# A change to a kernel

A Trainium2 kernel in raw Bass. Each change is traced through the code before it is run; then its result is given, and at the end why.

## The inputs

From the reference program:

~~~python
D_MODEL = 1024
BATCH = 1
SEQ = 512
DEPTH = 1
HG_HEADS = 4
HG_KDIM = 128
HG_VDIM = 128
HG_WIDTH = HG_HEADS * HG_KDIM
HG_CHUNK = 64
ATT_GROUPS = ((128, 1), (512, 4), (2048, 16))
ATT_HEADS_PER_GROUP = 4
ATT_HEAD_DIM = 128
N_ATT_HEADS = ATT_HEADS_PER_GROUP * len(ATT_GROUPS)
ATT_QKV_WIDTH = N_ATT_HEADS * ATT_HEAD_DIM
ATT_WIDTH = ATT_HEADS_PER_GROUP * ATT_HEAD_DIM
ATT_BLOCK = 128
ALIBI_MAX = 8.0
COL_WIDTHS = (HG_WIDTH, HG_WIDTH, HG_HEADS * HG_VDIM, HG_HEADS * HG_VDIM,
              ATT_QKV_WIDTH, ATT_QKV_WIDTH, ATT_QKV_WIDTH, D_MODEL, D_MODEL)
IN_COLS = sum(COL_WIDTHS)
D_FF = 2816
CONV_W = 3
N_MOD = 6
EPS = 1e-6
kernel_name = "hybrid_hgrn2_dilated_attn_convffn_adaln"
_drawn_inputs = setup_inputs
def setup_inputs(seed: int = 0) -> dict:
    key = jax.random.key(seed)
    ks = jax.random.split(key, 18)
    nrm = jax.random.normal
    f32 = jnp.float32
    D = D_MODEL
    return {
        "x": nrm(ks[0], (BATCH, SEQ, D), f32),
        "c": nrm(ks[1], (BATCH, D), f32),
        "w_ada": nrm(ks[2], (DEPTH, D, N_MOD * D), f32) * (0.5 * D ** -0.5),
        "b_ada": nrm(ks[3], (DEPTH, N_MOD * D), f32) * 0.01,
        "g_norm_mix": 1.0 + 0.02 * nrm(ks[4], (DEPTH, D), f32),
        "w_in": nrm(ks[5], (DEPTH, D, IN_COLS), f32) * D ** -0.5,
        "lb_logits": 0.1 * nrm(ks[6], (DEPTH + 1, HG_WIDTH), f32),
        "g_hg_norm": 1.0 + 0.02 * nrm(ks[7], (DEPTH, HG_HEADS, HG_VDIM), f32),
        "w_branch_a": nrm(ks[8], (DEPTH, HG_HEADS * HG_VDIM, D), f32) * (HG_HEADS * HG_VDIM) ** -0.5,
        "w_branch_b": nrm(ks[9], (DEPTH, ATT_WIDTH, D), f32) * ATT_WIDTH ** -0.5,
        "w_out": nrm(ks[10], (DEPTH, D, D), f32) * D ** -0.5,
        "g_norm_ffn": 1.0 + 0.02 * nrm(ks[11], (DEPTH, D), f32),
        "w_up": nrm(ks[12], (DEPTH, D, 2 * D_FF), f32) * D ** -0.5,
        "conv_w": nrm(ks[13], (DEPTH, CONV_W, D_FF), f32) * CONV_W ** -0.5,
        "conv_b": 0.01 * nrm(ks[14], (DEPTH, D_FF), f32),
        "w_down": nrm(ks[15], (DEPTH, D_FF, D), f32) * D_FF ** -0.5,
        "g_final": 1.0 + 0.02 * nrm(ks[16], (D,), f32),
    }
def setup_inputs(seed=0):
    import zlib
    import numpy as np
    out = dict(_drawn_inputs(seed))
    spreads = {}
    factors = {'b_ada': 3.143,
     'g_norm_mix': 4.412,
     'lb_logits': 8.0,
     'g_hg_norm': 7.074,
     'g_norm_ffn': 13.767,
     'conv_b': 39.059,
     'g_final': 8.287}
    for name, (base, spread) in spreads.items():
        noise = np.random.default_rng([zlib.crc32(name.encode()), seed]).standard_normal(out[name].shape)
        drawn = base * np.exp(spread * noise) if base else spread * noise
        out[name] = __import__('jax').numpy.asarray(drawn.astype(out[name].dtype))
    for name, factor in factors.items():
        out[name] = (out[name] * factor).astype(out[name].dtype)
    return out
~~~

## The kernel

This version passes the check below. Parts that the changes do not touch are left out, as marked.

~~~python
from contextlib import ExitStack
import numpy as np
import concourse.bass as bass
from concourse import mybir
F32 = mybir.dt.float32
F32R = mybir.dt.float32r
I8 = mybir.dt.int8
ALU = mybir.AluOpType
ACT = mybir.ActivationFunctionType
AX_X = mybir.AxisListType.X
P = 128
D = 1024
S = 512
KT = D // P
TT = S // P
# ... lines 16 to 23 left out
D_FF = 2816
FT = D_FF // P
EPS = 1e-6
# ... lines 27 to 35 left out
U_A = U_GB + 4
U_B = U_A + 2
# ... lines 38 to 44 stand in the diff
LEVELS = 7
SLOT_DIAG = 4
SLOT_DIAG_SUM = 5
SLOT_LEVEL = 6
SLOT_HVT = 6
SLOT_KDT, SLOT_UPD, SLOT_O, SLOT_SS = 13, 14, 15, 16
# ... lines 51 to 57 stand in the diff
    _n = MOD_FIRST + sum(len(v) for v in MOD_UNITS.values())
    MOD_UNITS[_u] = tuple(range(_n, _n + (2 if _u in MOD_TWICE else 1)))
# ... lines 60 to 65 left out
def plan_banks():
    uses, table, turn = [0] * 8, {}, {"gemm": 0, "small": 0, "rows": 0, "start": 0, "mod1": 0, "fourth": 0, "zero": 0, "one": 0, "turn": 0, "out": 0}
# ... lines 68 to 73 left out
        table[name] = (b, uses[b])
# ... lines 75 to 92 left out
    for half in range(2):
        for j in range(KT // 2):
            use(("xT2", half, j), "turn")
    base = list(uses)
# ... lines 97 to 104 stand in the diff
        p, what = divmod(u - U_PAIR, 3)
        return 4 if what == 2 and pair(p)[2] == 1 else 2
    if U_A <= u < U_OUT:
        return 4
    return 2 if u < U_OUT else 0
# ... lines 110 to 144 left out
BANKS = plan_banks()
# ... lines 146 to 153 left out
def layer_kernel(nc, x, c, w_ada, b_ada, g_norm_mix, w_in, lb_logits, g_hg_norm, w_branch_a, w_branch_b, w_out,
                 g_norm_ffn, w_up, conv_w, conv_b, w_down, g_final, out):
    with ExitStack() as ctx:
        BASE = 16512
        def at(name, kb, shape, dt=F32):
            return nc.alloc_sbuf_tensor_at(name, shape, dt, offset=BASE + int(kb * KB))
# ... lines 160 to 171 left out
        part = at("part", 96, [P, 2, 512])
# ... lines 173 to 210 left out
        sgb = at("sgb", 16, [P, KT, S])
        m_hi = at("m_hi", 90, [P, KT, S], F32R)
# ... lines 213 to 228 stand in the diff
        part2 = [at(f"part2_{i}", kb, [P, 256]) for i, kb in enumerate((78, 81.5, 85, 88.5))]
        B_ADA, G_MIX, G_FFN, G_HG, LB, N_VEC = 0, 48, 56, 64, 68, 76
        off = 200.0
        def small(name, cols, rows=P, dt=F32):
# ... lines 233 to 259 left out
        ssq = small("ssq", 12)
        ssp = small("ssp", 16)
# ... lines 262 to 271 left out
        bank = [ctx.enter_context(nc.psum_tensor(f"bank{i}", [P, 512], F32)) for i in range(8)]
        def sem(name):
            return ctx.enter_context(nc.semaphore(name))
        full = [sem(f"bank_full{b}") for b in range(8)]
        free = [sem(f"bank_free{b}") for b in range(8)]
        raw_in = [sem(f"raw_in{i}") for i in range(2)]
        hi_done = sem("hi_done")
# ... lines 279 to 290 stand in the diff
        mod1_done = sem("mod1_done")
        mod2_done = sem("mod2_done")
        part_chain = [sem("part_chain0"), sem("part_chain1")]
        gf_in = sem("gf_in")
# ... lines 295 to 301 left out
        sq_done = sem("sq_done")
        rstd_done = sem("rstd_done")
        xn_done = [sem("xn_act"), sem("xn_dve")]
# ... lines 305 to 311 stand in the diff
        ssq_done = sem("ssq_done")
# ... lines 313 to 325 left out
        mfull_done, mhi_done, mlo_done = sem("mfull_done"), sem("mhi_done"), sem("mlo_done")
# ... lines 327 to 334 stand in the diff
        x2_done, y_done, out_done = sem("x2_done"), sem("y_done"), sem("out_done")
        def claim(eng, name):
            b, n = BANKS[name]
            if n:
                eng.wait_ge(free[b], n)
            return bank[b]
        def filled(ins, name):
            ins.then_inc(full[BANKS[name][0]], 1)
        def ready(eng, name):
            b, n = BANKS[name]
            eng.wait_ge(full[b], n + 1)
            return bank[b]
        def release(ins, name):
            ins.then_inc(free[BANKS[name][0]], 1)
# ... lines 349 to 354 stand in the diff
        def h2_part(half, k):
# ... lines 356 to 358 left out
        def h2_low_count(half, k):
            return sum(h2_low_engine(half, j) == h2_low_engine(half, k) for j in range(k + 1))
        def h2_low_wait(eng, half, k):
            eng.wait_ge(h2_lo_done[half][h2_low_engine(half, k)], h2_low_count(half, k))
# ... lines 363 to 367 left out
        def cols_of(w, c0):
            return w[0][:, bass.ds(c0, 256)].rearrange("(k p) c -> p k c", p=P)
# ... lines 370 to 385 left out
        out_tok = out[0].rearrange("(t p) d -> p t d", p=P)
        block = ctx.enter_context(nc.Block())
        @block.sync
        def _(sp):
            def rows(dst, r0, src, n):
                sp.dma_start(dst[r0:r0 + n, :], src).then_inc(vec_in, 16)
            def load_unit(u, src, slot):
                sp.wait_ge(hi_done, u - 1)
                sp.wait_ge(lo_done, u - 1)
                width = src.shape[2]
                sp.dma_start(raw[slot][:, :].rearrange("p (k c) -> p k c", c=width), src).then_inc(raw_in[slot], 16)
            def gate_row(w):
                src = gates_dram[KT * w:KT * (w + 1), :].rearrange("(a k) p -> a (k p)", a=1)
                sp.dma_start((g1_row, g2_row)[w][:, :], src.broadcast_to([P, D])).then_inc(gate_in[w], 16)
            def group_rows(h):
                sp.dma_start(wg[h % 2][:, :, :], wg_dram[h:h + 1].broadcast_to([P, NG, S])).then_inc(wg_in[h % 2], 16)
            sp.dma_start(c_rows[:, :], c.rearrange("b (k p) -> (b k) p", p=P)).then_inc(c_in, 16)
            for t in range(TT):
                sp.dma_start(x_in[:, t, :], x_tok[:, t, :]).then_inc(x_in_s[t], 16)
            def ada_half(j, half):
# ... lines 406 to 412 stand in the diff
                                 unit_source(u)[:, 2 * j:2 * j + 2, :]).then_inc(share_in[j], 16)
# ... lines 414 to 431 left out
            sp.dma_start(raw[2][:, :].rearrange("p (k c) -> p k c", c=256), unit_source(2)).then_inc(raw_in[0], 16)
            for u in range(U_UP):
                if u >= 3:
                    load_unit(u, unit_source(u), u % 2)
                if u == SLOT_GATES + 4:
                    evacuated(sp, "gates")
                    sp.dma_start(gates_dram, gates[:, :]).then_inc(gates_out, 16)
                    sp.wait_ge(gates_out, 16)
                    ready(sp, ("O", PAIRS - 1, 1))
                    gate_row(0)
                if u == U_B + 2:
# ... lines 443 to 450 stand in the diff
                    sp.wait_ge(wg_out, 16)
                    group_rows(0)
                    ready(sp, ("mod2", max(MOD_UNITS)))
                    group_rows(1)
                if SLOT_BC + 3 < u <= SLOT_BC + 5:
                    h = u - SLOT_BC - 2
                    sp.wait_ge(ybfull_done, h - 1)
                    group_rows(h)
                if u - 1 == MOD_SLOT:
                    ready(sp, ("o", HEADS - 1))
                for n in MOD_UNITS.get(u - 1, ()):
# ... lines 462 to 483 stand in the diff
            def link(ins):
                n_chain[0] += 1
                ins.then_inc(pchain, 1)
                pool.wait_ge(pchain, n_chain[0])
            def select(t, pattern, base, mult, op=ALU.is_ge, fill=0.0):
                link(pool.affine_select(out=t, in_=t, compare_op=op, fill=fill, base=base, pattern=pattern,
# ... lines 490 to 494 left out
            pool.memset(epsc[:, :], EPS).then_inc(consts, 1)
# ... lines 496 to 532 left out
            def low_part(u, slot):
                pool.wait_ge(hi_done, u + 1)
                for i in range(4):
                    cols = slice(512 * i, 512 * i + 512)
                    ins = pool.tensor_tensor(wlo[slot][:, cols], raw[slot][:, cols], whi[slot][:, cols].bitcast(F32),
                                             ALU.subtract)
                ins.then_inc(lo_done, 1)
# ... lines 540 to 572 left out
            low_h2(0, 7)
# ... lines 574 to 603 stand in the diff
        def _(act):
            def high_part(slot, landed):
# ... lines 606 to 614 stand in the diff
                    else:
                        act.wait_ge(out_used, c + 1)
                elif u > 2:
                    ready(act, ("g", u - 2, tiles_of(u - 2) - 1))
                    if u == 3:
                        act.wait_ge(hi_done, 3)
                high_part(u % 2, 16 * (u // 2 + 1))
# ... lines 622 to 739 left out
            def softmax_exp(p):
                g, h0, _ = pair(p)
                for hh in range(2):
                    act.wait_ge(nmax_done, 2 * p + hh + 1)
                    at_ = 0
                    for q in range(TT):
                        n = sum(b[0] == q for b in blocks_of(p)) * P
                        col = (g * TT + q) * HEADS + h0 + hh
# ... lines 748 to 828 left out
            def row_square(c, t):
                cols = slice(512 * c, 512 * c + 512)
                evacuated(act, ("out", c, t))
                act.activation(xn_ffn[:, t, cols], x1[:, t, cols], ACT.Square,
                               accum_out=ssp[:, 4 * t + c:4 * t + c + 1]).then_inc(ssp_done, 1)
            def xn_again(t, cols):
                act.wait_ge(rstd_done, 2 + t)
                act.activation(xn_ffn[:, t, cols], x1[:, t, cols], ACT.Copy,
                               scale=rstd[:, TT + t:TT + t + 1]).then_inc(xn2_done[t], 1)
            def high_pair(half, j):
                k = 2 * j
                act.wait_ge(h2_tmp_done, half * KT // 2 + j + 1)
                act.activation(h_hi[:, k, HALF[half]], h2_part(half, k), ACT.Copy).then_inc(h2_hi_done, 1)
# ... lines 842 to 848 left out
                act.activation(h_hi[:, k, HALF[half]], h2_part(half, k), ACT.Copy).then_inc(h2_hi_done, 1)
            for u in range(U_UP):
                if u >= 2:
                    unit_high(u + 1)
                small_results(u)
                evacuate(u)
            high_part(1, 8 * (U_UP + 2))
# ... lines 856 to 899 stand in the diff
            scaled_out(3, slice(0, 512), y_last[3, 0], 6)
        @block.tensor
        def _(pe):
# ... lines 903 to 935 left out
            def unit_parts(u, slot, width):
                pe.wait_ge(lo_done, u + 1)
                return [w[slot][:, :].rearrange("p (k c) -> p k c", c=width) for w in (whi, wlo)]
            def three_passes(o, lhs, rhs, k, last_k, start=None, skip=False):
                for i, (a, bb) in enumerate(((0, 0), (0, 1), (1, 0))):
                    ins = mm(o, lhs[a], rhs[bb], start=(k == 0 and i == 0) if start is None else start and i == 0,
                             stop=k == last_k and i == 2, skip_group_check=skip)
                return ins
# ... lines 944 to 962 left out
            def first_two_tiles(u, width):
                slot = 2 if u == 2 else u % 2
                hi, lo = (w[slot][:, :].rearrange("p (k c) -> p k c", c=width) for w in (whi, wlo))
# ... lines 966 to 988 left out
            def out_products(u):
                c, kh = divmod(u - U_OUT, 2)
                parts = unit_parts(u, u % 2, 512)
# ... lines 992 to 1039 left out
            def small(u):
# ... lines 1041 to 1097 left out
                for p in range(PAIRS):
# ... lines 1099 to 1123 left out
                    if u == s + 2:
# ... lines 1125 to 1130 left out
                        for hh in range(2):
# ... lines 1132 to 1135 left out
                            for n, (q, k) in enumerate(blocks):
                                first = n == 0 or blocks[n - 1][0] != q
                                last = n == len(blocks) - 1 or blocks[n + 1][0] != q
# ... lines 1139 to 1148 left out
                if u in (SLOT_STAT, SLOT_STAT + 1):
                    name, src = (("mT", nmax), ("sT", ssum))[u - SLOT_STAT]
                    for g in range(NG):
                        b = claim(pe, (name, g))
                        for q in range(TT):
                            col = (g * TT + q) * HEADS
# ... lines 1155 to 1165 left out
            def growing_products(j, u):
# ... lines 1167 to 1170 left out
                parts = [w[u][:, :].rearrange("p (k c) -> p k c", c=256) for w in (whi, wlo)]
# ... lines 1172 to 1219 left out
            def up_tiles(name, half, i):
                parts = unit_parts(2 * i + U_UP + half, half, 256)
# ... lines 1222 to 1225 left out
            def first_values():
                hi, lo = (w[1][:, :].rearrange("p (k c) -> p k c", c=256) for w in (whi, wlo))
                pe.wait_ge(hi_done, U_UP + 2)
                for bk, n in two_banks("val"):
                    pe.wait_ge(free[bk], n)
# ... lines 1231 to 1235 left out
                pe.wait_ge(lo_done, U_UP + 2)
                for t, (bk, _) in enumerate(two_banks("val")):
# ... lines 1238 to 1240 left out
                    ins.then_inc(full[bk], 1)
            parts = unit_parts(U_UP, 0, 256)
            for bk, n in two_banks("gate"):
                pe.wait_ge(free[bk], n)
            for half in range(2):
                for k in range(KT):
                    h2_low_wait(pe, half, k)
                    up_step(two_banks("gate"), parts, k, HALF[half], half == 1)
# ... lines 1249 to 1278 stand in the diff
            def link(ins):
                n_chain[0] += 1
                ins.then_inc(dchain, 1)
                dve.wait_ge(dchain, n_chain[0])
# ... lines 1283 to 1288 left out
            def partial_sums(unit, sums):
# ... lines 1290 to 1301 left out
                tt(sums, sums, unit[:, 1, :], ALU.add).then_inc(part_done, 1)
            def pair_sums(j):
                acc = bank[6][:, :]
                if j:
                    dve.wait_ge(pair_done, j)
                if j >= 2:
# ... lines 1308 to 1314 stand in the diff
                    elif k < KT - 1:
                        link(stt(acc, ada[j][:, k, :], sc, acc, ALU.mult, ALU.add))
                    else:
                        stt(part[:, j % 2, :], ada[j][:, k, :], sc, acc, ALU.mult, ALU.add).then_inc(pair_done, 1)
# ... lines 1319 to 1322 left out
            def modulated(j):
# ... lines 1324 to 1326 left out
                tt(a1[:, cols], b[:, 2:4], weighted_bias[:, cols], ALU.add).then_inc(mod1_done, 1)
                release(tt(mod[:, cols], b[:, 0:2], vec[:, B_ADA + 2 * j:B_ADA + 2 * j + 2], ALU.add), ("mod1", j))
            def low_h(k):
                dve.wait_ge(h_hi_done, k + 1)
                tt(h_lo[:, k, :], h_part(k), h_hi[:, k, :].bitcast(F32), ALU.subtract).then_inc(h_lo_done[k], 1)
            def low_h2(half, k):
                dve.wait_ge(h2_hi_done, half * KT + k + 1)
                tt(h_lo[:, k, HALF[half]], h2_part(half, k), h_hi[:, k, HALF[half]].bitcast(F32),
                   ALU.subtract).then_inc(h2_lo_done[half][0], 1)
# ... lines 1336 to 1362 left out
            def small_results(u):
                if u == SLOT_DIAG:
                    for h in range(HEADS):
                        dve.wait_ge(f_done, h + 1)
                        q, kk, dst = (a[:, h, :].rearrange("p (pr two tok) -> p pr two tok", two=2, tok=P)
# ... lines 1368 to 1701 left out
            for u in range(U_UP):
# ... lines 1703 to 1709 left out
                if u == SLOT_KDT:
# ... lines 1711 to 1713 left out
                    link(ins)
                if u == SLOT_SS + 2:
                    for h in range(HEADS):
# ... lines 1717 to 1756 stand in the diff
        "w_out", "g_norm_ffn", "w_up", "conv_w", "conv_b", "w_down", "g_final"]
# ... lines 1758 to 1772 left out
~~~

## The check

Each version is built for the chip and then run in the instruction-level simulator with its race detector on. The run must end, and the outputs must be finite and agree with the reference within bounds. A version can fail by a data race, a semaphore race, a deadlock, NaN or inf, wrong values, a read of memory that it has not written, or a refusal by the build. The simulator fills memory that was never written with NaN and refuses most reads of bytes that still belong to an earlier tile.

## Change 1, to the kernel above

~~~diff
--- before.py
+++ after.py
@@ -38,7 +38,12 @@
 U_OUT = U_B + 2
 U_UP = U_OUT + 4
 U_DOWN = U_UP + FT
-N_UNITS = U_DOWN + FT // 2
+STEPS = FT // 2
+PRODUCTS = {1: ((0, 1), 0), 5: ((2, 3), 0), 7: ((4, 5), 1), 3: ((4, 5), 0), 4: ((6, 7), 0), 2: ((6, 7), 1), 6: ((0, 1), 1)}
+FIRST, SECOND = (3, 4), ((1, 5, 7), (2, 6))
+SLOTS = 6
+PARTS = ((0, 4), (4, 8), (8, STEPS))
+LAST_ORDER = ((0, 1), (1, 1), (0, 0), (1, 0), (2, 0), (2, 1), (3, 0), (3, 1))
 C_HG, C_AQ = 3 * HW, 4 * HW
 C_AK, C_AV = C_AQ + NG * HW, C_AQ + 2 * NG * HW
 C_GATES = C_AQ + 3 * NG * HW
@@ -51,7 +56,7 @@
 SLOT_STAT = U_PAIR + 3 * PAIRS + 2
 SLOT_BC = SLOT_STAT + 3
 MOD_FIRST = 8
-OUT_HALVES = ((1, 0), (1, 1), (2, 0), (2, 1), (3, 0), (3, 1))
+OUT_HALVES = ((2, 0), (2, 1), (3, 0), (3, 1))
 MOD_SLOT, MOD_TWICE = 17, (19, 20, 22, 23, 26)
 MOD_UNITS = {}
 for _u in range(MOD_SLOT, MOD_SLOT + 11):
@@ -97,8 +102,11 @@
     for i, name in enumerate(("gate0", "gate1", "val0", "val1")):
         table[name] = (i, base[i])
         uses[i] += FT // 2
-    for b in range(8):
-        table[("y", b // 2, b % 2)] = (b, uses[b])
+    for q in (3, 4, 1, 5, 7, 2, 6):
+        for j in range(2):
+            b = PRODUCTS[q][0][j]
+            table[("P", q, j)] = (b, uses[b])
+            uses[b] += 1
     return table
 def tiles_of(u):
     if U_PAIR <= u < U_HG:
@@ -213,16 +221,32 @@
         m_lo = at("m_lo", 32, [P, KT, S], F32R)
         x1 = at("x1", 48, [P, TT, D])
         g1_row = at("g1_row", 72, [P, D])
-        g2_row = at("g2_row", 112, [P, D])
-        gf_row = at("gf_row", 108, [P, D])
+        g2_row = at("g2_row", 44, [P, D])
+        gf_row = at("gf_row", 196, [P, D])
         xn_ffn = at("xn_ffn", 0, [P, TT, D])
         h_tmp2 = [at("h_tmp2a", 116, [P, 2, S]), at("h_tmp2b", 44, [P, 2, S])]
-        act_hi = at("act_hi", 0, [P, FT, S], F32R)
-        act_lo = at("act_lo", 64, [P, FT, S], F32R)
-        conv = at("conv", 44, [P, 2, S])
-        gelu = at("gelu", 116, [P, 2, S])
-        xg = at("xg", 168, [P, TT, D])
+        gated_up = at("gated_up", 44, [P, 2, S])
+        mix_hi = at("mix_hi", 0, [P, 3, STEPS, 256], F32R)
+        mix_lo = at("mix_lo", 64, [P, 3, STEPS, 256], F32R)
+        mix = at("mix", 64, [P, 4, STEPS, 256])
+        mix2_hi = [at(f"mix2_hi{i}", 11 * i, [P, STEPS, 256], F32R) for i in range(2)]
+        mix2_lo = [at(f"mix2_lo{i}", kb, [P, STEPS, 256], F32R) for i, kb in enumerate((97, 33))]
+        mix2 = [at(f"mix2_{i}", kb, [P, STEPS, 256]) for i, kb in enumerate((97, 33))]
+        own_hi = at("own_hi", 200.5, [P, 2, 256], F32R)
+        own_lo = at("own_lo", 202.5, [P, 2, 256], F32R)
+        dn_raw = at("dn_raw", 108, [P, 2048])
+        dn_hi = at("dn_hi", 116, [P, 2, 512], F32R)
+        dn_lo = at("dn_lo", 110, [P, 2, 512], F32R)
+        def three(name, kb, step, dt=F32):
+            return at(name, kb, [P, 3, step], dt)[:, :, 0:512]
+        places = ((120, 136, 512), (128, 152, 512), (126, 150, 2048), (144, 160, 512), (168, 174, 512), (108, 114, 512))
+        sl_raw = [three(f"sl_raw{i}", a, n) for i, (a, _, n) in enumerate(places)]
+        sl_hi = [three(f"sl_hi{i}", b, n, F32R) for i, (_, b, n) in enumerate(places)]
+        sl_lo = [three(f"sl_lo{i}", a, n, F32R) for i, (a, _, n) in enumerate(places)]
+        y_sum = at("y_sum", 180, [P, TT, D])
+        xg = at("xg", 64, [P, TT, D])
         squares = at("squares", 184, [P, TT, D])
+        x2_squares = at("x2_squares", 80, [P, TT, D])
         masks = at("masks", 116, [P, LEVELS, 2, P // 2], I8)
         diag = at("diag", 118, [P, S], I8)
         ada2 = [at(f"ada2_{i}", 16 + 8 * i, [P, KT, 256]) for i in range(2)]
@@ -279,12 +303,18 @@
         share_in = [sem(f"share_in{j}") for j in range(KT // 2)]
         hi_share, lo_share = sem("hi_share"), sem("lo_share")
         lo_done = sem("lo_done")
-        down_used = sem("down_used")
+        own_hi_done, own_lo_done = sem("own_hi_done"), sem("own_lo_done")
+        mix_done, mixhi_done, mixlo_done = sem("mix_done"), sem("mixhi_done"), sem("mixlo_done")
+        mix2hi_done, mix2lo_done = sem("mix2hi_done"), sem("mix2lo_done")
+        dn_diff, dnhi_done, dnlo_done, dn_used = (
+            sem("dn_diff"), sem("dnhi_done"), sem("dnlo_done"), sem("dn_used"))
+        slsum_done, slhi_done, sl_used = sem("slsum_done"), sem("slhi_done"), sem("sl_used")
+        sllo_done = [sem("sllo_pool"), sem("sllo_dve")]
         out_used = sem("out_weights_used")
         x_in_s = [sem(f"x_landed{t}") for t in range(TT)]
         x_again = sem("x_again")
         c_in, vec_in = sem("c_in"), sem("vec_in")
-        ada_in = [[sem(f"ada_in{j}_{half}") for half in range(2)] for j in range(KT // 2)]
+        landings = [sem(f"landings{i}") for i in range(2 * (KT // 2))]
         pair_done = sem("ada_pair_summed")
         ada2_in = [sem(f"ada2_in{i}") for i in range(2)]
         part_done = sem("part_done")
@@ -305,7 +335,6 @@
         xn2_done = [sem(f"xn_ffn_tile{t}") for t in range(TT)]
         h2_tmp_done, h2_hi_done = sem("h2_tmp_done"), sem("h2_hi_done")
         h2_lo_done = [[sem(f"h2_lo_{eng}_half{half}") for eng in ("dve", "pool")] for half in range(2)]
-        mean0_done = sem("mean0_done")
         h_hi_done = sem("h_hi_done")
         h_lo_done = [sem(f"h_lo{k}") for k in range(KT)]
         ssp_done = sem("ssp_done")
@@ -327,8 +356,7 @@
         gp_done = sem("gp_done")
         gates_out = sem("gates_out")
         gate_in = [sem(f"gate_in{w}") for w in range(2)]
-        conv0_done, tap_done, gelu_done, ahi_done, alo_done = (
-            sem("conv0_done"), sem("tap_done"), sem("gelu_done"), sem("ahi_done"), sem("alo_done"))
+        conv0_done, tap_done, gelu_done = sem("conv0_done"), sem("tap_done"), sem("gelu_done")
         xg_done = sem("xg_done")
         root_last = sem("root_last")
         y_last = {(t, half): sem(f"y_tile{t}_half{half}") for t, half in OUT_HALVES}
@@ -349,6 +377,15 @@
         def evacuated(eng, name):
             b, n = BANKS[name]
             eng.wait_ge(free[b], n + 1)
+        def up_over(eng, name, i=STEPS - 1):
+            b, n = BANKS[f"{name}1"]
+            eng.wait_ge(full[b], i + (n + 1))
+        def landed(n):
+            return 32 + sum(32 if m < STEPS else 16 for m in range(n % SLOTS, n + 1, SLOTS))
+        def products_of(n):
+            return SECOND[0] if n < STEPS else SECOND[1]
+        def rows_after(t, half):
+            return LAST_ORDER.index((t, half)) + 1
         def h_part(k):
             return h_tmp[:, k % 4, :]
         HALF = [slice(0, S // 2), slice(S // 2, S)]
@@ -406,7 +443,7 @@
                 ks = slice(4 * half, 4 * half + 4)
                 for i in range(2):
                     sp.dma_start(ada[j][:, ks, 256 * i:256 * i + 256],
-                                 cols_of(w_ada, D * i + 256 * j)[:, ks, :]).then_inc(ada_in[j][half], 16)
+                                 cols_of(w_ada, D * i + 256 * j)[:, ks, :]).then_inc(landings[2 * j + half], 16)
             def first_shares(j):
                 for u in range(2):
                     sp.dma_start(raw[u][:, 512 * j:512 * j + 512].rearrange("p (k c) -> p k c", c=256),
@@ -443,8 +480,6 @@
                     ready(sp, ("g", U_B - 1, 3))
                     sp.wait_ge(yblo_done, HEADS)
                     sp.dma_start(x1[:, :, :], x_tok).then_inc(x_again, 16)
-                    gate_row(1)
-                    sp.dma_start(gf_row[:, :], g_final.rearrange("(a d) -> a d", a=1).broadcast_to([P, D])).then_inc(gf_in, 16)
                 if u == SLOT_BC + 3:
                     sp.wait_ge(crow_done, 1)
                     sp.dma_start(wg_dram, m_row[:, :, :]).then_inc(wg_out, 16)
@@ -462,22 +497,57 @@
                     if n >= MOD_FIRST + 2:
                         sp.wait_ge(part_done, n - MOD_FIRST - 1)
                     sp.dma_start(ada2[n % 2][:, :, :], cols_of(w_ada, 256 * n)).then_inc(ada2_in[n % 2], 16)
-            with sp.Fori(0, FT // 2) as i:
+            def down_rows(i):
+                return w_down[0][bass.ds(i * 256, 256), :].rearrange("(k p) c -> p k c", p=P)
+            def load_down(i):
+                sp.dma_start(dn_raw[:, :].rearrange("p (k c) -> p k c", k=2), down_rows(i)).then_inc(landings[SLOTS], 16)
+            def load_up(i):
                 load_unit(2 * i + U_UP, cols_of(w_up, i * 256), 0)
                 load_unit(2 * i + U_UP + 1, cols_of(w_up, i * 256 + D_FF), 1)
-            def down_rows(i):
-                return w_down[0][bass.ds(i * 256, 256), :].rearrange("(k p) c -> p k c", p=P)
-            with sp.Fori(0, FT // 4) as i:
-                load_unit(2 * i + U_DOWN, down_rows(2 * i), 0)
-                load_unit(2 * i + U_DOWN + 1, down_rows(2 * i + 1), 1)
-            load_unit(N_UNITS - 1, down_rows(FT // 2 - 1), 0)
-            sp.wait_ge(y_done, 1)
-            sp.dma_start(out_tok[:, 0, :], x1[:, 0, :]).then_inc(out_done, 16)
+            def load_slot(n):
+                raw_, got, i = sl_raw[n % SLOTS], landings[n % SLOTS], n % STEPS
+                if n >= SLOTS:
+                    sp.wait_ge(sl_used, n - SLOTS + 1)
+                rows_ = w_down[0][256 * i:256 * i + 256, :].rearrange("(k p) (b c) -> p k b c", p=P, b=2)
+                if n < STEPS:
+                    sp.dma_start(raw_[:, 0:2, :], rows_[:, 1, :, :]).then_inc(got, 16)
+                    sp.dma_start(raw_[:, 2, :], rows_[:, 0, 0, :]).then_inc(got, 16)
+                else:
+                    sp.dma_start(raw_[:, 0:2, :], rows_[:, 0, :, :]).then_inc(got, 16)
+            load_up(0)
+            load_up(1)
+            load_down(0)
+            with sp.Fori(1, STEPS - 1) as i:
+                load_up(i + 1)
+                sp.wait_ge(dn_used, i)
+                load_down(i)
+            sp.wait_ge(lo_done, U_DOWN - 1)
+            load_slot(0)
+            sp.wait_ge(lo_done, U_DOWN)
+            load_slot(1)
+            up_over(sp, "gate")
+            load_slot(2)
+            sp.wait_ge(dn_used, STEPS - 1)
+            load_down(STEPS - 1)
+            up_over(sp, "val")
+            load_slot(3)
+            load_slot(4)
+            sp.wait_ge(own_lo_done, STEPS)
+            sp.wait_ge(mix_done, STEPS)
+            gate_row(1)
+            sp.dma_start(gf_row[:, :], g_final.rearrange("(a d) -> a d", a=1).broadcast_to([P, D])).then_inc(gf_in, 16)
+            b, n = BANKS["P", FIRST[1], 1]
+            sp.wait_ge(full[b], n + 1)
+            for n in range(5, 2 * STEPS):
+                load_slot(n)
+            for t in range(2):
+                sp.wait_ge(y_done, t + 1)
+                sp.dma_start(out_tok[:, t, :], x1[:, t, :]).then_inc(out_done, 16)
             for t, half in OUT_HALVES:
                 cols = slice(512 * half, 512 * half + 512)
                 sp.wait_ge(y_last[t, half], 1)
                 sp.dma_start(out_tok[:, t, cols], x1[:, t, cols]).then_inc(out_done, 16)
-            sp.wait_ge(out_done, 16 * (1 + len(OUT_HALVES)))
+            sp.wait_ge(out_done, 16 * (2 + len(OUT_HALVES)))
         @block.gpsimd
         def _(pool):
             n_chain = [0]
@@ -574,30 +644,49 @@
             for k in range(1, KT, 2):
                 low_h2(1, k)
             low_part(U_UP + 1, 1)
-            with pool.Fori(0, (N_UNITS - U_UP) // 2 - 1) as i:
+            def low_down(i):
+                pool.wait_ge(dnhi_done, i + 1)
+                for b in range(2):
+                    ins = pool.tensor_tensor(dn_lo[:, b, :], dn_raw[:, 512 * (b + 1):512 * (b + 2)],
+                                             dn_hi[:, b, :].bitcast(F32), ALU.subtract)
+                ins.then_inc(dnlo_done, 1)
+            def low_slot(n):
+                s_ = n % SLOTS
+                pool.wait_ge(slhi_done, n + 1)
+                for b in (2, 1) if n < STEPS else (0,):
+                    ins = pool.tensor_tensor(sl_lo[s_][:, b, :], sl_raw[s_][:, b, :], sl_hi[s_][:, b, :].bitcast(F32),
+                                             ALU.subtract)
+                ins.then_inc(sllo_done[0], 1)
+            with pool.Fori(0, STEPS - 1) as i:
                 low_part(2 * i + U_UP + 2, 0)
                 low_part(2 * i + U_UP + 3, 1)
-            low_part(N_UNITS - 1, 0)
+                low_down(i)
+            low_slot(0)
+            low_slot(1)
+            low_down(STEPS - 1)
+            for n in range(2, 2 * STEPS):
+                low_slot(n)
             pool.wait_ge(gf_in, 16)
             def final_weight(t, half):
                 cols = slice(512 * half, 512 * half + 512)
-                pool.wait_ge(x2_done, 2 * t + half + 1)
+                pool.wait_ge(x2_done, rows_after(t, half))
                 pool.tensor_tensor(xg[:, t, cols], x1[:, t, cols], gf_row[:, cols], ALU.mult).then_inc(xg_done, 1)
             def last_root(t):
                 col = slice(2 * TT + t, 2 * TT + t + 1)
-                pool.wait_ge(sq_done, TT + 2 * t + 1)
-                link(pool.tensor_scalar(ssq[:, col], ssp[:, 2 * t:2 * t + 1], 1.0, EPS, ALU.mult, ALU.add))
-                pool.wait_ge(sq_done, TT + 2 * t + 2)
-                link(pool.tensor_tensor(ssq[:, col], ssq[:, col], ssp[:, 2 * t + 1:2 * t + 2], ALU.add))
+                first, last = sorted((0, 1), key=lambda half: rows_after(t, half))
+                pool.wait_ge(sq_done, TT + rows_after(t, first))
+                link(pool.tensor_scalar(ssq[:, col], ssp[:, 2 * t + first:2 * t + first + 1], 1.0, EPS, ALU.mult, ALU.add))
+                pool.wait_ge(sq_done, TT + rows_after(t, last))
+                link(pool.tensor_tensor(ssq[:, col], ssq[:, col], ssp[:, 2 * t + last:2 * t + last + 1], ALU.add))
                 pool.tensor_tensor(rstd[:, col], ssq[:, col], mhalf[:, 0:1], ALU.pow).then_inc(root_last, 1)
+            final_weight(0, 1)
+            final_weight(1, 1)
             final_weight(0, 0)
-            final_weight(0, 1)
             last_root(0)
             final_weight(1, 0)
-            final_weight(1, 1)
             last_root(1)
+            final_weight(2, 0)
             last_root(2)
-            final_weight(2, 0)
             final_weight(3, 0)
             last_root(3)
         @block.scalar
@@ -606,9 +695,7 @@
                 act.wait_ge(raw_in[slot], landed - 16)
                 act.activation(whi[slot][:, :], raw[slot][:, :], ACT.Copy).then_inc(hi_done, 1)
             def unit_high(u):
-                if u > U_DOWN + 1:
-                    act.wait_ge(down_used, u - 1 - U_DOWN)
-                elif u >= U_OUT + 2:
+                if u >= U_OUT + 2:
                     c, kh = divmod(u - 2 - U_OUT, 2)
                     if kh:
                         ready(act, ("out", c, TT - 1))
@@ -856,44 +943,93 @@
             for j in range(KT // 2):
                 high_pair(1, j)
             CW = convc[:, :]
-            with act.Fori(0, FT // 2) as i:
+            def first_tap(i):
                 for t in range(2):
                     bk, n = BANKS[f"gate{t}"]
                     act.wait_ge(full[bk], i + (n + 1))
-                    act.activation(conv[:, t, :], bank[bk][:, :], ACT.Identity,
+                    act.activation(gated_up[:, t, :], bank[bk][:, :], ACT.Identity,
                                    scale=CW[:, bass.ds(2 * i + (2 * FT + t), 1)],
                                    bias=CW[:, bass.ds(2 * i + (3 * FT + t), 1)]).then_inc(conv0_done, 1)
-                high_part(0, 8 * (U_UP + 4) + 16 * i)
+            def gelus(i):
                 for t in range(2):
                     bk, n = BANKS[f"gate{t}"]
                     act.wait_ge(free[bk], i + (n + 1))
-                    act.activation(gelu[:, t, :], conv[:, t, :], ACT.Gelu_apprx_tanh).then_inc(gelu_done, 1)
+                    act.activation(gated_up[:, t, :], gated_up[:, t, :], ACT.Gelu_apprx_tanh).then_inc(gelu_done, 1)
+            def high_down(i):
+                act.wait_ge(dn_diff, i + 1)
+                act.activation(dn_hi[:, :, :], dn_raw[:, 512:1536].rearrange("p (b c) -> p b c", b=2),
+                               ACT.Copy).then_inc(dnhi_done, 1)
+            def high_own(i):
                 for t in range(2):
                     bk, n = BANKS[f"val{t}"]
                     act.wait_ge(free[bk], i + (n + 1))
-                    act.activation(act_hi[:, bass.ds(2 * i + t, 1), :].rearrange("p a s -> p (a s)"), gelu[:, t, :],
-                                   ACT.Copy).then_inc(ahi_done, 1)
+                corners = gated_up[:, :, :].rearrange("p t (j s) -> p (t j) s", j=2)[:, 0:4:3, :]
+                act.activation(own_hi[:, :, :], corners, ACT.Copy).then_inc(own_hi_done, 1)
+            def high_mix(i):
+                act.wait_ge(mix_done, i + 1)
+                act.activation(mix_hi[:, :, bass.ds(i, 1), :].rearrange("p c a s -> p c (a s)"),
+                               mix[:, 0:3, bass.ds(i, 1), :].rearrange("p c a s -> p c (a s)"),
+                               ACT.Copy).then_inc(mixhi_done, 1)
+            def high_slot(n):
+                s_, q = n % SLOTS, len(products_of(n))
+                act.wait_ge(slsum_done, n + 1)
+                act.activation(sl_hi[s_][:, 0:q, :], sl_raw[s_][:, 0:q, :], ACT.Copy).then_inc(slhi_done, 1)
+            def kept_product(q):
+                half = 1 if q == 3 else 0
+                for j in range(2):
+                    b = ready(act, ("P", q, j))
+                    for t in (j, 2 + j):
+                        ins = act.activation(y_sum[:, t, 512 * half:512 * half + 512], b[:, :], ACT.Copy)
+                    release(ins, ("P", q, j))
+            def high_mix2(part):
+                a, b = PARTS[part]
+                act.wait_ge(sl_used, b)
+                for i in range(2):
+                    act.activation(mix2_hi[i][:, a:b, :], mix2[i][:, a:b, :], ACT.Copy).then_inc(mix2hi_done, 1)
+            first_tap(0)
+            with act.Fori(0, STEPS - 1) as i:
+                high_part(0, 8 * (U_UP + 4) + 16 * i)
+                gelus(i)
+                high_down(i)
+                up_over(act, "val", i)
                 high_part(1, 8 * (U_UP + 4) + 16 * i)
-            for u in range(U_DOWN + 2, N_UNITS):
-                unit_high(u)
+                high_own(i)
+                high_mix(i)
+                act.wait_ge(own_lo_done, i + 1)
+                first_tap(i + 1)
+            i = STEPS - 1
+            high_slot(0)
+            gelus(i)
+            high_slot(1)
+            high_down(i)
+            up_over(act, "val")
+            high_slot(2)
+            high_own(i)
+            high_mix(i)
+            for n in range(3, 2 * STEPS):
+                high_slot(n)
+                if n == 3:
+                    kept_product(3)
+                if n == 4:
+                    kept_product(4)
+                if n in (8, 11, 14):
+                    high_mix2((8, 11, 14).index(n))
             def scaled_out(t, cols, landed, weighted):
                 act.wait_ge(xg_done, weighted)
                 act.wait_ge(root_last, t + 1)
                 act.activation(x1[:, t, cols], xg[:, t, cols], ACT.Copy,
                                scale=rstd[:, 2 * TT + t:2 * TT + t + 1]).then_inc(landed, 1)
             def square(t, half):
-                act.wait_ge(x2_done, 2 * t + half + 1)
+                act.wait_ge(x2_done, rows_after(t, half))
                 cols = slice(512 * half, 512 * half + 512)
-                act.activation(squares[:, t, cols], x1[:, t, cols], ACT.Square, scale=D ** -0.5,
+                act.activation(x2_squares[:, t, cols], x1[:, t, cols], ACT.Square, scale=D ** -0.5,
                                accum_out=ssp[:, 2 * t + half:2 * t + half + 1]).then_inc(sq_done, 1)
-            for t, half in ((0, 0), (0, 1), (1, 0)):
+            for t, half in LAST_ORDER[0:4]:
                 square(t, half)
-            scaled_out(0, slice(0, D), y_done, 2)
-            square(1, 1)
+            scaled_out(0, slice(0, D), y_done, 3)
+            scaled_out(1, slice(0, D), y_done, 4)
             square(2, 0)
             square(2, 1)
-            scaled_out(1, slice(0, 512), y_last[1, 0], 3)
-            scaled_out(1, slice(512, D), y_last[1, 1], 4)
             scaled_out(2, slice(0, 512), y_last[2, 0], 5)
             square(3, 0)
             square(3, 1)
@@ -1249,30 +1385,68 @@
                     if half == 0 and k == 6:
                         turned(1)
             first_values()
-            with pe.Fori(0, FT // 2 - 1) as i:
+            def first_down(i, start, stop):
+                pe.wait_ge(own_lo_done, i + 1)
+                pe.wait_ge(dnlo_done, i + 1)
+                for b, q in enumerate(FIRST):
+                    for j in range(2):
+                        o = claim(pe, ("P", q, j)) if start else bank[BANKS["P", q, j][0]]
+                        tok = slice(j * P, (j + 1) * P)
+                        ins = three_passes(o[:, :], [a[:, b, tok] for a in (own_hi, own_lo)], [w[:, b, :] for w in (dn_hi, dn_lo)],
+                                           0, 0 if stop else 1, start=start, skip=True)
+                        if stop:
+                            filled(ins, ("P", q, j))
+                if not stop:
+                    ins.then_inc(dn_used, 1)
+            def up_and_down(i, start):
                 up_tiles("gate", 0, i + 1)
+                first_down(i, start, False)
                 up_tiles("val", 1, i + 1)
-            def down_tiles(i, tiles):
-                u = U_DOWN + i
-                parts = unit_parts(u, u % 2, 1024)
-                pe.wait_ge(alo_done, 2 * i + 2)
-                for t in tiles:
-                    tok = slice(t * P, (t + 1) * P)
-                    for half in range(2):
-                        if i == 0:
-                            claim(pe, ("y", t, half))
-                        for kk in range(2):
-                            k = 2 * i + kk
-                            ins = three_passes(bank[2 * t + half][:, :], [a[:, k, tok] for a in (act_hi, act_lo)],
-                                               [w[:, kk, half * 512:half * 512 + 512] for w in parts], k, FT - 1)
-                        if i == FT // 2 - 1:
-                            filled(ins, ("y", t, half))
+            def slot_product(n, q, j):
+                s_, i, order = n % SLOTS, n % STEPS, products_of(n)
+                b = {1: 2, 5: 1, 7: 0, 2: 0, 6: 1}[q]
+                pe.wait_ge(sllo_done[q in (7, 6)], n + 1)
+                if i == 0:
+                    claim(pe, ("P", q, j))
+                tok = slice(j * P, (j + 1) * P)
+                if n < STEPS:
+                    acts = [a[:, order.index(q), i, tok] for a in (mix_hi, mix_lo)]
+                else:
+                    pe.wait_ge(mix2lo_done, 2 * (1 + [i < last for _, last in PARTS].index(True)))
+                    acts = [a[order.index(q)][:, i, tok] for a in (mix2_hi, mix2_lo)]
+                ins = three_passes(bank[BANKS["P", q, j][0]][:, :], acts, [w[s_][:, b, :] for w in (sl_hi, sl_lo)], i, STEPS - 1,
+                                   skip=True)
+                if i == STEPS - 1:
+                    filled(ins, ("P", q, j))
                 return ins
-            for i in range(FT // 2 - 2):
-                down_tiles(i, range(TT)).then_inc(down_used, 1)
-            for tiles in ((0, 1, 2), (3,)):
-                for i in (FT // 2 - 2, FT // 2 - 1):
-                    down_tiles(i, tiles)
+            up_and_down(0, True)
+            with pe.Fori(1, STEPS - 1) as i:
+                up_and_down(i, False)
+            pe.wait_ge(mixlo_done, STEPS - 1)
+            for n in range(3):
+                for q in (1, 5):
+                    for j in range(2):
+                        slot_product(n, q, j)
+            first_down(STEPS - 1, False, True)
+            for j in range(2):
+                for n in range(3):
+                    ins = slot_product(n, 7, j)
+                    if j:
+                        ins.then_inc(sl_used, 1)
+            for n in range(3, 2 * STEPS - 3):
+                if n == STEPS - 1:
+                    pe.wait_ge(mixlo_done, STEPS)
+                for q in products_of(n):
+                    for j in range(2):
+                        ins = slot_product(n, q, j)
+                        if n == STEPS and (q, j) == (2, 0):
+                            ins.then_inc(sl_used, 1)
+                if n != STEPS - 1:
+                    ins.then_inc(sl_used, 1)
+            for j in range(2):
+                for q in SECOND[1]:
+                    for n in range(2 * STEPS - 3, 2 * STEPS):
+                        slot_product(n, q, j)
         @block.vector
         def _(dve):
             n_chain = [0]
@@ -1308,7 +1482,7 @@
                     ready(dve, ("mod1", j - 2))
                 for k in range(KT):
                     if k % 4 == 0:
-                        dve.wait_ge(ada_in[j][k // 4], 16 * 2)
+                        dve.wait_ge(landings[2 * j + k // 4], 16 * 2)
                     sc = csilu[:, k:k + 1]
                     if k == 0:
                         link(ts(acc, ada[j][:, k, :], sc, None, ALU.mult))
@@ -1717,40 +1891,141 @@
                         dve.wait_ge(rs_done, h + 1)
                         stt(yh[:, h, :], o_sb[:, h, :], vec[:, G_HG + h:G_HG + h + 1], o_rs[:, h, :], ALU.mult, ALU.mult)
             CW = convc[:, :]
-            with dve.Fori(0, FT // 2) as i:
+            def taps(i):
                 for t in range(2):
                     dve.wait_ge(conv0_done, 2 * i + t + 1)
                     bk = BANKS[f"gate{t}"][0]
-                    tt_ = conv[:, t, 1:S]
+                    tt_ = gated_up[:, t, 1:S]
                     stt(tt_, bank[bk][:, 0:S - 1], CW[:, bass.ds(2 * i + (FT + t), 1)], tt_, ALU.mult,
                         ALU.add).then_inc(tap_done, 1)
                     dve.wait_ge(tap_done, 2 * i + t + 1)
-                    tt_ = conv[:, t, 2:S]
+                    tt_ = gated_up[:, t, 2:S]
                     stt(tt_, bank[bk][:, 0:S - 2], CW[:, bass.ds(2 * i + t, 1)], tt_, ALU.mult,
                         ALU.add).then_inc(free[bk], 1)
+            def down_differences(i):
+                dve.wait_ge(landings[SLOTS], 16 * (i + 1) + 32)
+                blocks = dn_raw[:, :].rearrange("p (b c) -> p b c", b=4)
+                tt(blocks[:, 1:3, :], blocks[:, 1:3, :], blocks[:, ::-3, :], ALU.subtract).then_inc(dn_diff, 1)
+            def gate_times_value(i):
                 for t in range(2):
                     bk, n = BANKS[f"val{t}"]
                     dve.wait_ge(full[bk], i + (n + 1))
                     dve.wait_ge(gelu_done, 2 * i + t + 1)
-                    tt(gelu[:, t, :], gelu[:, t, :], bank[bk][:, :], ALU.mult).then_inc(free[bk], 1)
+                    tt(gated_up[:, t, :], gated_up[:, t, :], bank[bk][:, :], ALU.mult).then_inc(free[bk], 1)
+            def up_written(i):
                 for t in range(2):
-                    dve.wait_ge(ahi_done, 2 * i + t + 1)
-                    hi = act_hi[:, bass.ds(2 * i + t, 1), :].rearrange("p a s -> p (a s)")
-                    lo = act_lo[:, bass.ds(2 * i + t, 1), :].rearrange("p a s -> p (a s)")
-                    tt(lo, gelu[:, t, :], hi.bitcast(F32), ALU.subtract).then_inc(alo_done, 1)
+                    bk, n = BANKS[f"val{t}"]
+                    dve.wait_ge(free[bk], i + (n + 1))
+            def mixes(i):
+                (e0, e1), (o0, o1) = ([gated_up[:, t, 256 * j:256 * j + 256] for j in range(2)] for t in range(2))
+                def sums(slots):
+                    return mix[:, slots, bass.ds(i, 1), :].rearrange("p c a s -> p c (a s)")
+                def one(tile):
+                    return tile[:, bass.ds(i, 1), :].rearrange("p a s -> p (a s)")
+                tt(sums(slice(0, 4, 3)), gated_up[:, 0, :].rearrange("p (j s) -> p j s", j=2),
+                   o1.unsqueeze(1).broadcast_to([P, 2, 256]), ALU.add)
+                tt(one(mix[:, 1, :, :]), e0, o0, ALU.add)
+                tt(one(mix[:, 2, :, :]), o0, o1, ALU.subtract)
+                tt(one(mix2[1]), e1, e0, ALU.subtract).then_inc(mix_done, 1)
+            def low_own(i):
+                dve.wait_ge(own_hi_done, i + 1)
+                corners = gated_up[:, :, :].rearrange("p t (j s) -> p (t j) s", j=2)[:, 0:4:3, :]
+                tt(own_lo[:, :, :], corners, own_hi[:, :, :].bitcast(F32), ALU.subtract).then_inc(own_lo_done, 1)
+            def low_mix(i):
+                dve.wait_ge(mixhi_done, i + 1)
+                hi, lo, whole = (a.rearrange("p c a s -> p c (a s)") for a in (
+                    mix_hi[:, :, bass.ds(i, 1), :], mix_lo[:, :, bass.ds(i, 1), :], mix[:, 0:3, bass.ds(i, 1), :]))
+                tt(lo, whole, hi.bitcast(F32), ALU.subtract).then_inc(mixlo_done, 1)
+            def slot_sum(n):
+                s_ = sl_raw[n % SLOTS]
+                dve.wait_ge(landings[n % SLOTS], landed(n))
+                if n < STEPS:
+                    ins = tt(s_[:, 0:3:2, :], s_[:, 0:3:2, :], s_[:, 1:2, :].broadcast_to([P, 2, 512]), ALU.add)
+                else:
+                    ins = tt(s_[:, 1, :], s_[:, 1, :], s_[:, 0, :], ALU.add)
+                ins.then_inc(slsum_done, 1)
+            def low_slot(n):
+                s_, b = n % SLOTS, 0 if n < STEPS else 1
+                dve.wait_ge(slhi_done, n + 1)
+                tt(sl_lo[s_][:, b, :], sl_raw[s_][:, b, :], sl_hi[s_][:, b, :].bitcast(F32),
+                   ALU.subtract).then_inc(sllo_done[1], 1)
+            def low_mix2(part):
+                a, b = PARTS[part]
+                for i in range(2):
+                    dve.wait_ge(mix2hi_done, 2 * part + i + 1)
+                    tt(mix2_lo[i][:, a:b, :], mix2[i][:, a:b, :], mix2_hi[i][:, a:b, :].bitcast(F32),
+                       ALU.subtract).then_inc(mix2lo_done, 1)
+            def y_cols(t, half):
+                return y_sum[:, t, 512 * half:512 * half + 512]
+            def finished(q, j, t, half):
+                b, cols = ready(dve, ("P", q, j)), slice(512 * half, 512 * half + 512)
+                link(tt(b[:, :], b[:, :], y_cols(t, half), ALU.add))
+                link(tt(b[:, :], b[:, :], g2_row[:, cols], ALU.mult))
+                tt(x1[:, t, cols], x1[:, t, cols], b[:, :], ALU.add).then_inc(x2_done, 1)
+            def product_1(j):
+                b = ready(dve, ("P", 1, j))
+                for q in FIRST:
+                    evacuated(dve, ("P", q, j))
+                tt(y_cols(j, 0), y_cols(j, 0), b[:, :], ALU.add)
+                ins = tt(y_cols(2 + j, 1), y_cols(2 + j, 1), b[:, :], ALU.add)
+                release(ins, ("P", 1, j))
+                evacuated(dve, ("P", 1, j))
+            def product_5(j):
+                b = ready(dve, ("P", 5, j))
+                link(tt(y_cols(j, 0), y_cols(j, 0), b[:, :], ALU.subtract))
+                finished(5, j, j, 1)
+            def product_2(j):
+                b = ready(dve, ("P", 2, j))
+                link(tt(y_cols(2 + j, 1), y_cols(2 + j, 1), b[:, :], ALU.subtract))
+                finished(2, j, 2 + j, 0)
+            with dve.Fori(0, STEPS - 1) as i:
+                taps(i)
+                down_differences(i)
+                gate_times_value(i)
+                up_written(i)
+                mixes(i)
+                low_own(i)
+                low_mix(i)
+            i = STEPS - 1
+            slot_sum(0)
+            slot_sum(1)
+            taps(i)
+            slot_sum(2)
+            low_slot(0)
+            low_slot(1)
+            down_differences(i)
+            gate_times_value(i)
+            up_written(i)
+            mixes(i)
+            low_own(i)
+            low_mix(i)
+            for n in range(3, 2 * STEPS):
+                slot_sum(n)
+                low_slot(n - 1)
+                if n in (9, 12, 16):
+                    low_mix2((9, 12, 16).index(n))
+                if n == 14:
+                    product_1(0)
+                    product_1(1)
+                    dve.wait_ge(gate_in[1], 16)
+                if n == 15:
+                    product_5(0)
+                if n == 16:
+                    product_5(1)
+                if n == 17:
+                    finished(7, 0, 0, 0)
+                if n == 18:
+                    finished(7, 1, 1, 0)
+            low_slot(2 * STEPS - 1)
             dve.wait_ge(gf_in, 16)
-            dve.wait_ge(gate_in[1], 16)
             def weighted_out(t, half):
                 cols = slice(512 * half, 512 * half + 512)
                 dve.wait_ge(root_last, t + 1)
                 stt(x1[:, t, cols], x1[:, t, cols], rstd[:, 2 * TT + t:2 * TT + t + 1], gf_row[:, cols], ALU.mult,
                     ALU.mult).then_inc(y_last[t, half], 1)
-            for t in range(TT):
-                for half in range(2):
-                    cols = slice(512 * half, 512 * half + 512)
-                    b = ready(dve, ("y", t, half))
-                    link(tt(b[:, :], b[:, :], g2_row[:, cols], ALU.mult))
-                    tt(x1[:, t, cols], x1[:, t, cols], b[:, :], ALU.add).then_inc(x2_done, 1)
+            for j in range(2):
+                product_2(j)
+                finished(6, j, 2 + j, 1)
             weighted_out(2, 1)
             weighted_out(3, 1)
 _INS = ["x", "c", "w_ada", "b_ada", "g_norm_mix", "w_in", "lb_logits", "g_hg_norm", "w_branch_a", "w_branch_b",
~~~

### Trace

1. Hunks, in order.
- Constants: `STEPS`=11, `PRODUCTS`, `SLOTS`=6, `PARTS`, `LAST_ORDER`; `OUT_HALVES` keeps tiles 2 and 3.
- `plan_banks`: `("P",q,j)` replaces `("y",…)`.
- SBUF: `g2_row` 44, `gf_row` 196, `gated_up` 44, `mix*`, `own_*` 200.5/202.5, `dn_*`, `sl_*`, `y_sum` 180, `xg` 64, `x2_squares` 80.
- Semaphores: 14 new, 4 removed, `ada_in` becomes `landings[0..7]`.
- Helpers `up_over`, `landed`, `products_of`, `rows_after`.
- SP: gate and `gf_row` loads move later; `load_down`, `load_slot`; two whole-tile stores.
- Pool: `low_down`, `low_slot`, reordered tail.
- ACT: `down_used` branch removed; new loop, `kept_product`, `high_mix2`.
- PE: `first_down`, `slot_product`.
- DVE: `mixes`, `slot_sum`, `product_*`, `finished`.

2. `landings` counts. `ada_half` makes two DMAs each, leaving 32. `landed(0)`=32+32=64, `landed(6)`=96, `landed(11)`=32+32+16=80 on slot 5, which matches two DMAs for n<11 and one after. `load_slot(n)` waits `sl_used >= n-5`, so a slot's semaphore never carries two loads. `landings[6]`: wait 16(i+1)+32, 48 at i=0; `load_down(i)` waits `dn_used >= i`, raised by `first_down(i-1)`, giving 10 in all; the last wait is 10. Counts agree.

3. Algebra. A=[[e0,o0],[e1,o1]], B11/B12 are k=0 halves, B21/B22 are k=1. `dn_raw` blocks are B11,B12,B21,B22; `blocks[:,1:3] - blocks[:, ::-3]` gives B12−B22 and B21−B11. `own` is (e0,o1): P3, P4 as in Strassen. Slot n<11 holds B21,B22,B11; after `slot_sum`: B21+B22, B22, B11+B22. q=1 takes b=2 with `mix[0]`=e0+o1; q=5 takes B22 with e0+o0; q=7 takes b=0 with o0−o1. `mix[:,3]` starts at 64+33=97 KiB, which is `mix2[0]`, and holds e1+o1, multiplied by B11 (P2). P6 is (e1−e0)(B11+B12). `y_sum` half 0 starts as P4, half 1 as P3. C11=P4+P1−P5+P7, C12=P3+P5, C21=P4+P2, C22=P3+P1−P2+P6. All four are right. The name `mix2_0` is read over bytes written as `mix`; these are raw fixed-address tensors, and the step cannot be closed further from the printed lines.

4. Banks. Gate uses 0,1, val 2,3; P3 takes 4,5, P4 6,7, free during the loop. P1 claims 0,1 at base+11 frees (last `taps`), P5 2,3. P7 claims 4,5 after `kept_product(3)`. PE order: slots 0–2 for q 1,5, `first_down(10)` fills P3/P4, then claims P7. ACT runs `high_slot(3)` before `kept_product(3)`: it needs `slot_sum(3)`, whose load waits only on `up_over(sp,"val")`. `kept_product(4)` follows `high_slot(4)`, likewise free of PE's blocked claim. No cycle arises.

5. P6 claims banks 0,1 at n=11, needing `release` in `product_1`, done at DVE n==14. Does DVE reach 14? `slot_sum(14)` needs `load_slot(14)`, waiting `sl_used >= 9`, PE n=8: satisfied. `low_slot(13)` needs `high_slot(13)`; ACT's `high_mix2(1)` at n=11 waits `sl_used >= 8`, `high_mix2(2)` at n=14 waits 11. `sl_used` reaches 3 after the q=7 block, 10 after n=9; n=10 adds nothing; (n=11,q=2,j=0) makes 11, before the P6 claim. That product needs `mix2lo_done >= 2` (DVE n=9) and P4 released. PE n=15 needs `mix2lo_done >= 4` (DVE 12); n=19 needs 6 (DVE 16, load needs `sl_used >= 11`). `load_slot(21)` needs 16, raised after n=15 (12 after n=11, then +1). The total is 19 after n=18. The chain closes.

6. `mix2_hi` overlays `mix_hi[0]`, `[1]` at 0 and 11 KiB; columns a:b are overwritten after `sl_used >= b`, steps 0..b−1 read. For b=11 the increment sits on the following matmul, and matmuls complete in program order (the Trainium skill, TensorE: Matmul & The Clock Gate). `mix2[1]` at 33–44 overlaps nothing live.

7. Slot overlays. From `part` at 96 and units of 8 KiB, `places` interleave with `raw/whi/wlo`, whose addresses are left out; the waits `lo_done`, `up_over` guard them on unseen addresses. Slot 5 (108–120) overlays `dn_raw` 108–116 and `dn_hi` 116–120, loaded after `full` of ("P",4,1), the last matmul of `first_down(10)`: closed. `dn_lo` 110–114 is `dn_raw` blocks 1,2, in place. Slot 2 has step 2048: raw pieces 126,134,142 (2 KiB each), hi 150,158,166; slot 0 raw 120–126, slot 1 raw 128–134, slot 0 hi 136–142, slot 3 raw 144–150, slot 1 hi 152–158, slot 3 hi 160–166. These are disjoint. The declared extent reaches 174 but is sliced to 0:512.

8. `gated_up` at 44–48. `first_tap(0)` waits on `full` of gate, after PE waited for all h2 lows, so `h_tmp2b` is dead. `first_tap(i+1)` waits `own_lo_done >= i+1` and `high_mix(i)` waited `mix_done`: DVE readers finished. `gelus` in place follows `free[bk]` from the last tap. `high_own` waits val frees. `g2_row` DMA waits `own_lo_done` and `mix_done` at 11; ACT's read is behind `own_hi_done`. Closed.

9. `own_hi` rewrite. `high_own(i+1)` follows val frees of step i+1, whose matmuls come after `first_down(i)` in `up_and_down`; i=10 the same. `dn_hi` rewrite: `high_down(i+1)` ← `dn_diff` ← DMA ← `dn_used`. Ordered. `own_hi` at 200.5 overlays the `small` area from 200.0; which smalls lie at 200.5–204.5 is in lines left out. `convc`, `ssp`, `rstd`, `mhalf` are used later, so this is an open risk. End: 16512+204.5·1024=225,920 bytes against 229,376: fits.

10. `mix` at 64–108 against `g1_row` (72), `m_hi` (90), `part2`: all earlier phases, behind PE's gate fills. `mix_hi` at 0 overlays `xn_ffn`, as `act_hi` did, and is reached only after val fills of step 0, after the xT2 turns on PE. `h_hi/h_lo` addresses are left out; `y_sum` 180–196 is first written after ("P",3) fills, after all up matmuls. `gf_row` at 196–200 is loaded after `mix_done` 11, also past them.

11. Same-engine order on `y_sum`. The Trainium skill (VectorE: DVE Perf Modes) warns that a DVE read-after-write needs a wait. `product_1` ends with `evacuated` on its last instruction; the first `tt` on `y_cols(j,0)` precedes it on the FIFO queue. `product_5` links before `finished`; `product_2` likewise. In `mixes` the four writes are disjoint and the increment rides the last. `up_written` guards the read of the products. `low_mix` writes in place after `mixhi_done`. `product_1` waits both `kept_product` releases.

12. Tail. `xg` (64–80) and `x2_squares` (80–96) overlay `mix_lo` 64–97. `final_weight(0,1)` writes `xg[:,0,512:]` at 66–68 after x2_done 1 (P5,j=0 full); bytes 64–75 are `mix_lo[0]`, read by q=1, earlier. `square(0,1)` writes 82–84, inside `mix_lo[1]` (75–86), step 7..8 columns, long read; for (1,1) tile 1 starts at 84, half 1 is 86–88, `mix_lo[2]` steps 0–1, read long before. `xg` tile 3 ends at 78. `mix2_lo[0]` at 97 is untouched. `x2_done` order matches `LAST_ORDER`. `xg_done` 3,4,5,6 match the pool order. `ssp` columns reuse follows as before. `scaled_out(0)` overwrites `x1` tile 0 after `root_last` 1 (both squares) and `xg_done` 3. `weighted_out(2,1)` waits `root_last` 3. `out_done` is 16·6 for six stores.

13. Operands. Each DVE `tt` has at most one PSUM input (the Trainium skill, PSUM — Partial Sum Buffer); in `finished` the in-place bank is the single one. Pool touches no PSUM. `first_down` uses `start=True` only at i=0, each product in its own bank. ACT reads of P3/P4 banks precede PE's claim. The negative step `::-3` and the broadcasts are ordinary access patterns whose acceptance by the builder is unknown.

14. Forecast. No deadlock, count mismatch or algebra error follows from the printed lines. The riskiest accesses are the `mix2_hi` overwrite, closed by `act.wait_ge(sl_used, b)`, and slot 5, closed by `sp.wait_ge(full[b], n + 1)`. Remaining risks lie in unseen addresses (slots over weight buffers, `own_*` over smalls). A pass is expected.

Verdict before the run: it passes the check (chance of passing: 62 in 100).

### Result

The version read memory that it had not written, or went out of bounds.

~~~text
RuntimeError: Attempt to read data for sbuf tensor mix2_0_124 (id: 81) accessed memory that's potentially conflicting with
  - mix_119 (line 167, 
~~~

## Trying a fix

Step 3 left this open: `mix2_0_124` is the refused reader and `mix_119` the conflicting tensor; the message is cut after line 167. The repair must read those bytes under the name that wrote them; aliasing `mix[:, 3]` keeps the paired write in `mixes`.

~~~diff
--- before.py
+++ after.py
@@ -232,5 +232,5 @@
         mix2_hi = [at(f"mix2_hi{i}", 11 * i, [P, STEPS, 256], F32R) for i in range(2)]
         mix2_lo = [at(f"mix2_lo{i}", kb, [P, STEPS, 256], F32R) for i, kb in enumerate((97, 33))]
-        mix2 = [at(f"mix2_{i}", kb, [P, STEPS, 256]) for i, kb in enumerate((97, 33))]
+        mix2 = [mix[:, 3, :, :], at("mix2_1", 33, [P, STEPS, 256])]
         own_hi = at("own_hi", 200.5, [P, 2, 256], F32R)
         own_lo = at("own_lo", 202.5, [P, 2, 256], F32R)
~~~

`high_mix2(0)` and `low_mix2` now read bytes 97 to 108 KiB through `mix`, which wrote them; addresses, counts and engine order stay the same. `mix2_lo[0]` replaces only columns already read, as `mix_lo` does. Slicing an access pattern again is already done in `one(mix[:, 1, :, :])`. The remaining risk lies past the old stop: `own_hi` and `own_lo` over small tensors in left-out lines, and the tail. A pass is more likely than not. Chance of passing: 80 in 100.

The patched version passed the check.

The run confirms that reading the bytes through `mix` satisfies the check, and that nothing past the old stop fails it, small tensors under `own_hi` and `own_lo` included. It shows nothing about the chip, where the patched version was not run. The patch only quiets the check: instructions, addresses and waits stay the same. It gives up the separate name, with no overlap or part of the change lost. No other printed place needs the same mend. The word "must" in the try is too strong: by the same rule, writing e1+o1 under `mix2[0]`, as `mixes` writes `mix2[1]`, would also give writer and reader one name (not run). Of the bytes from 97 to 108 KiB, `high_mix2(0)` reads only the first 4 KiB; the calls for parts 1 and 2 read the rest.

## Why change 1 failed

The deciding rule is the check's refusal of a read, through one tensor, of bytes that belong to another. Before the change, `act_hi` and `act_lo` were read under the names that had written them. By the code, a chip would read the intended sums either way (not run on a chip): ACT has passed `mix_done >= 11` in `high_mix(i)` at i=10 before `high_mix2(0)`.

The trace in hindsight. Step 3 found the place and let it go: "the step cannot be closed further from the printed lines." It left open whether the ownership check spares fixed-address tensors.

The printed lines decided the case. The check refuses "most reads of bytes that still belong to an earlier tile", and in the failing version `mix2[0]` has two readers, `high_mix2` and `low_mix2`, and no printed writer. The overlays `mix_lo`, `dn_lo`, `sl_lo` and `mix2_lo` are each written under their own name before they are read. Step 14 then left this open point out and was wrong to place all remaining risk in unseen addresses.

Step 1 miscounts. There are 16 new semaphores, not 14, because `sllo_done` holds two, and two `y_last` semaphores go besides the four that it counts (`down_used`, `mean0_done`, `ahi_done`, `alo_done`). Step 12 says that `xg` tile 3 ends at 78; the tile spans 76–80, and 78 is the end of the half that `final_weight(3, 0)` writes, so nothing rests on it.

To carry over. When a change declares a second fixed-address tensor over bytes that another tensor's writes fill, list the writers of the new name. Where it reads bytes that were last written under the other name, this simulator refuses most such reads even if the addresses and waits are right.
